# A change to a kernel

A Trainium2 kernel in raw Bass. Each change is traced through the code before it is run; then its result is given, and at the end why.

## The inputs

From the reference program:

~~~python
D_MODEL = 1024
BATCH = 1
SEQ = 256
DEPTH = 2
CHUNK = 64
N_A_LAYERS = max(1, DEPTH // 2)
N_B_LAYERS = DEPTH - N_A_LAYERS
N_HEADS = 16
HEAD_DIM = D_MODEL // N_HEADS
Q_BLOCK = 128
CONV_K = 31
N_EXPERTS = 16
N_GROUPS = 4
EXPERTS_PER_GROUP = N_EXPERTS // N_GROUPS
TOP_K = 2
D_EXPERT = D_MODEL
MOE_BLOCK = 256
ALPHA = (2.0 * DEPTH) ** 0.25
BETA = (8.0 * DEPTH) ** -0.25
LN_EPS = 1e-5
kernel_name = "yoco_conformer_fox_grouped_moe_deepnorm"
_drawn_inputs = setup_inputs
def setup_inputs(seed: int = 0) -> dict:
    key = jax.random.key(seed)
    ks = jax.random.split(key, 32)
    D, H, F, E = D_MODEL, N_HEADS, D_EXPERT, N_EXPERTS
    f32 = jnp.float32
    def nrm(i, shape, scale):
        return jax.random.normal(ks[i], shape, f32) * scale
    w_kvf = jnp.concatenate([
        nrm(20, (D, D), D ** -0.5),
        nrm(21, (D, D), BETA * D ** -0.5),
        nrm(22, (D, H), 0.1 * D ** -0.5)], axis=1)
    return {
        "x": nrm(0, (BATCH, SEQ, D), 1.0),
        "c": nrm(1, (BATCH, D), 1.0),
        "w_ada": nrm(2, (DEPTH, D, 6 * D), 0.1 * D ** -0.5),
        "b_ada": nrm(3, (DEPTH, 6 * D), 0.01),
        "ln_mix_g": 1.0 + nrm(4, (DEPTH, D), 0.02),
        "ln_mix_b": nrm(5, (DEPTH, D), 0.02),
        "ln_ffn_g": 1.0 + nrm(6, (DEPTH, D), 0.02),
        "ln_ffn_b": nrm(7, (DEPTH, D), 0.02),
        "w_pw1": nrm(8, (N_A_LAYERS, D, 2 * D), D ** -0.5),
        "b_pw1": nrm(9, (N_A_LAYERS, 2 * D), 0.01),
        "w_dw": nrm(10, (N_A_LAYERS, CONV_K, 1, D), CONV_K ** -0.5),
        "b_dw": nrm(11, (N_A_LAYERS, D), 0.01),
        "conv_ln_g": 1.0 + nrm(12, (N_A_LAYERS, D), 0.02),
        "conv_ln_b": nrm(13, (N_A_LAYERS, D), 0.02),
        "w_pw2": nrm(14, (N_A_LAYERS, D, D), BETA * D ** -0.5),
        "b_pw2": nrm(15, (N_A_LAYERS, D), 0.01),
        "w_ada_kv": nrm(16, (D, 2 * D), 0.1 * D ** -0.5),
        "b_ada_kv": nrm(17, (2 * D,), 0.01),
        "w_kvf": w_kvf,
        "b_f": 1.0 + 4.0 * jax.random.uniform(ks[23], (H,), f32),
        "w_q": nrm(24, (N_B_LAYERS, D, D), D ** -0.5),
        "w_o": nrm(25, (N_B_LAYERS, D, D), BETA * D ** -0.5),
        "router_w": nrm(26, (D, E), D ** -0.5),
        "router_b": nrm(27, (E,), 0.01),
        "w_gate": nrm(28, (DEPTH, E, D, F), D ** -0.5),
        "w_up": nrm(29, (DEPTH, E, D, F), D ** -0.5),
        "w_down": nrm(30, (DEPTH, E, F, D), BETA * F ** -0.5),
    }
def setup_inputs(seed=0):
    import zlib
    import numpy as np
    out = dict(_drawn_inputs(seed))
    spreads = {}
    factors = {'b_pw1': 3.617, 'conv_ln_g': 3.615, 'b_ada_kv': 4.046}
    for name, (base, spread) in spreads.items():
        noise = np.random.default_rng([zlib.crc32(name.encode()), seed]).standard_normal(out[name].shape)
        drawn = base * np.exp(spread * noise) if base else spread * noise
        out[name] = __import__('jax').numpy.asarray(drawn.astype(out[name].dtype))
    for name, factor in factors.items():
        out[name] = (out[name] * factor).astype(out[name].dtype)
    return out
~~~

## The kernel

This version passes the check below. Parts that the changes do not touch are left out, as marked.

~~~python
import collections
import math
from contextlib import ExitStack
import concourse.bass as bass
from concourse import mybir
F32 = mybir.dt.float32
I32 = mybir.dt.int32
ALU = mybir.AluOpType
ACT = mybir.ActivationFunctionType
AX = mybir.AxisListType
P = 128
BANK = 512
SLOTS = 32
STRIPS = 4
# ... lines 15 to 17 left out
def trunk_kernel(nc, x, c, w_ada, b_ada, ln_mix_g, ln_mix_b, ln_ffn_g, ln_ffn_b,
# ... lines 19 to 21 left out
    DEPTH, E, D, F = w_gate.shape
    SEQ = x.shape[1]
# ... lines 24 to 34 left out
    QUART = D // STRIPS
    NC = QUART // P
# ... lines 37 to 82 left out
        if index in BY_VECTOR:
# ... lines 84 to 103 left out
    down_h = w_down.rearrange("l e (h q p c) f -> (l e) h p q c f", h=2, p=P, c=NC)
    ctx = ExitStack()
    with ctx:
        def sb(name, shape, dt=F32):
            return ctx.enter_context(nc.sbuf_tensor(name, shape, dt))
        def sem(name):
            return ctx.enter_context(nc.semaphore(name))
# ... lines 111 to 113 left out
        xs = sb("xs", [P, TT, D])
# ... lines 115 to 125 left out
        before = sb("before", [P, P])
# ... lines 127 to 146 left out
        r_p = sb("r_p", [P, TT, E])
        r_rk = sb("r_rk", [P, 2 * GROUPS, PER])
        r_sel = sb("r_sel", [P, TT, E])
        r_gs = sb("r_gs", [P, TT, GROUPS])
        r_gr = sb("r_gr", [P, TT, GROUPS])
        r_w = sb("r_w", [P, TT, E])
        r_wn = sb("r_wn", [P, TT, E])
        r_s = sb("r_s", [P, TT])
        r_n = sb("r_n", [P, E])
        r_start = sb("r_start", [P, E])
        place = [sb(f"place{i}", [P, TT]) for i in range(2)]
        late = [sb(f"late{i}", [P, TT]) for i in range(2)]
        share = [sb(f"share{i}", [P, TT]) for i in range(2)]
        blocks_i = sb("blocks_i", [1, E], I32)
        at = [0]
        def part(n, **kw):
            a = work[:, at[0]:at[0] + n]
# ... lines 164 to 169 stand in the diff
        hhT_all = part(MOST * QUART)
        hhT = part(QUART, to="p (c s) -> p c s", c=NC)
        yb = part(QUART)
        G = part(TT * SLOTS, to="p (t s) -> p t s", t=TT)
        GW = [part(TT * P, to="p (t r s) -> p t r s", t=TT, r=STRIPS) for _ in range(2)]
        GWT = part(SEQ)
        r_over = part(E * SEQ // SLOTS, to="p (e m) -> p e m", e=E)
        r_before = part(E * E, to="p (e f) -> p e f", e=E)
        r_hit = part(TT * E, to="p (t e) -> p t e", t=TT)
        r_pos = part(TT * E, to="p (t e) -> p t e", t=TT)
        r_ge = part(2 * GROUPS * PER * PER, to="p (r i j) -> p r i j", i=PER, j=PER)
        r_gt = part(2 * GROUPS * PER * PER, to="p (r i j) -> p r i j", i=PER, j=PER)
        g2b = part(QUART)
        assert at[0] <= 7168 + KD * SEQ - EXTRA * KH * D
        spare = work[:, 7168 + KD * SEQ - KH * D:7168 + KD * SEQ]
        parts = work[:, 0:2 * SEQ].rearrange("p (b t) -> p b t", b=2)
        at[0] = 0
        U = part(KD * (SEQ + PAD + 1), to="p (k t) -> p k t", k=KD)
        CV = part(KD * SEQ, to="p (k t) -> p k t", k=KD)
        colrows = part(D)
        brow = part(D)
        SG = part(2 * SEQ, to="p (b t) -> p b t", b=2)
        crstd = part(SEQ)
        taps4 = CV[:, KD - 1, :].rearrange("p (g k m) -> p g k m", g=4, k=KD)
        at[0] = 0
        KT = part(KD * SEQ, to="p (k t) -> p k t", k=KD)
        QT = part(KD * SEQ, to="p (k t) -> p k t", k=KD)
        V = part(TT * D, to="p (t d) -> p t d", t=TT)
        fparts = part(2 * SEQ, to="p (b t) -> p b t", b=2)
        part(2 * 2 * HEADS)
        fz, fe = (part(TT * HEADS, to="p (t h) -> p t h", t=TT) for _ in range(2))
# ... lines 201 to 206 stand in the diff
        rT = xs[:, :, :].rearrange("p t d -> p (t d)").rearrange("p (k t) -> p k t", k=KD)
        at[0] = 3 * KD * SEQ
        ltok = part(TT * HEADS, to="p (t h) -> p t h", t=TT)
        rmax, nmax, rsum, rinv = (part(2 * HEADS, to="p (i s) -> p i s", i=PAIRS) for _ in range(4))
        PRT = [hflat[:, 4 * 3 * P:5 * 3 * P], part(3 * P)]
        assert at[0] <= 7168 - SEQ
        def diagonal(i, s):
            return (QT, KT)[s // 2][:, i, (s % 2) * P:(s % 2 + 1) * P]
        PS = ctx.enter_context(nc.psum_tensor("PS", [P, 8, BANK], F32))
        B_GATE, B_UP, B_Y, B_M = 4, 5, 6, 7
        gate_ps, up_ps, X_ps, XT_ps = (PS[:, b, 0:QUART] for b in (4, 5, 6, 7))
        hhT_ps, y_ps, GWT_ps = (PS[:, b, QUART:2 * QUART] for b in (4, 7, 6))
        def sums(t, s):
            at = QUART * (STRIPS * t + s) if STRIPS == 2 else BANK * s + QUART * t
            return PS[:, at // BANK, at % BANK:at % BANK + QUART]
        landed = [sem(f"landed{i}") for i in range(RING + EXTRA)]
        half_free = sem("half_free")
# ... lines 224 to 278 left out
        z_ready = sem("z_ready")
        y_ready = sem("y_ready")
        y_read = sem("y_read")
        ln_var = sem("ln_var")
        ln_sd = sem("ln_sd")
        logits_parted = sem("logits_parted")
        parts_copied = sem("parts_copied")
        parts_kept = sem("parts_kept")
        logits_done = sem("logits_done")
        lmax_ready = sem("lmax_ready")
        lexp_ready = sem("lexp_ready")
        sel_ready = sem("sel_ready")
        pos_done = sem("pos_done")
        routed = sem("routed")
        G_built = sem("G_built")
        GW_built = sem("GW_built")
        X_summed = sem("X_summed")
# ... lines 296 to 301 stand in the diff
        up_done = sem("up_done")
        sil_ready = sem("sil_ready")
        hh_ready = sem("hh_ready")
        hh_turned = sem("hh_turned")
        hhT_kept = sem("hhT_kept")
        hhT_copied = sem("hhT_copied")
        GW_turned = sem("GW_turned")
        GWT_copied = sem("GWT_copied")
        down_half = sem("down_half")
        down_done = sem("down_done")
        none_pending = sem("none_pending")
        G_begun = sem("G_begun")
        GW_begun = sem("GW_begun")
        moved_on = sem("moved_on")
        late_on = sem("late_on")
        combined = sem("combined")
        counted = sem("counted")
# ... lines 319 to 360 left out
        def sums_chunks(t, h):
            tile = PS[:, 2 * h:2 * h + 2, QUART * t:QUART * (t + 1)]
# ... lines 363 to 378 left out
        block = ctx.enter_context(nc.Block())
        @block.sync
        def _(sp):
            def load(index, source):
# ... lines 383 to 395 left out
                else:
                    where = where.rearrange("p (q c f) -> p q c f", q=source.shape[1], c=NC)
                sp.dma_start(where, source).then_inc(landed[home[index]], 16)
            def load_wide(index, w):
                for j in range(ADA_G):
                    load(index + j, w[j])
            def load_pair(index, w):
                for h in range(2):
                    load(index + h, w[h])
            def load_experts(index, l):
                for e in range(E):
                    for m, w in enumerate((gate_h, up_h, down_h)):
                        for h in range(2):
                            load(index + 6 * e + 2 * m + h, w[l * E + e, h])
# ... lines 410 to 426 left out
        def _(pool):
# ... lines 428 to 471 left out
            for i, f in enumerate(CONV_PE):
                for q in range(4):
                    last = pool.tensor_tensor(stacks(i)[:, q], lane[:, :].unsqueeze(1).to_broadcast([P, FOURS, 32]),
                                              taps4[:, q, f, :].unsqueeze(2).to_broadcast([P, FOURS, 32]), ALU.mult)
# ... lines 476 to 485 left out
            def affine(to, gain, offset, scale, shift):
                pool.tensor_tensor(acol[:, to, 0, :], lncol[:, gain, :], mcol[:, scale[0], scale[1], :], ALU.mult).then_inc(acol_part, 1)
                pool.tensor_tensor(acol[:, to, 1, :], lncol[:, offset, :], mcol[:, scale[0], scale[1], :], ALU.mult).then_inc(acol_part, 1)
# ... lines 489 to 494 left out
            def pass_tiles_on(l):
                pool.wait_ge(routed, l + 1)
                for e in range(E):
                    if e == 2 and l == 0:
                        pool.wait_ge(col_copied, 3)
                    blocks = pool.value_load(blocks_i[0:1, e:e + 1], min_val=1, max_val=SEQ // SLOTS)
                    pool.reg_add(n_pool, n_pool, blocks)
                    n = pool.snap(n_pool)
                    for used in (gate_half, gate_done, up_half, up_done, down_half, down_done):
                        pool.wait_ge(used, n)
                        pool.sem_inc(expert_free, 1)
            n_pool = ctx.enter_context(pool.register("blocks_pool"))
            pool.reg_mov(n_pool, 0)
# ... lines 508 to 515 left out
        def _(act):
            def load_rows(row, src):
                act.dma_start(rows[row:row + src.shape[0], :], src).then_inc(rows_in, 16)
            for t in range(TT):
                act.dma_start(xs[:, t, :], x[0, t * P:(t + 1) * P, :]).then_inc(x_in, 16)
            act.wait_ge(c_in, 16)
            act.activation(cact[:, :], cact[:, :], ACT.Silu).then_inc(c_acted, 1)
# ... lines 523 to 548 left out
            def copy_cols(bank, first, end):
# ... lines 550 to 552 left out
                act.activation(mcol[:, first:end, :, :].rearrange("p r v k -> p (r v k)").rearrange("p (r q j) -> p j q r", q=4, j=4),
                               PS[:, bank, 0:16 * n].rearrange("p (j q r) -> p j q r", j=4, q=4), ACT.Copy).then_inc(col_copied, 1)
            def keep_g2(l):
                act.wait_ge(g2_spread, l + 1)
                act.activation(g2b, PS[:, (7, 6)[l], BANK - QUART:BANK], ACT.Copy).then_inc(g2_kept, 1)
            norms = [0]
            def layer_norm_root(*columns_of):
                l, of_moe = divmod(norms[0] // TT, 2)
                if not of_moe:
                    act.wait_ge(y_ready, l + 1)
                    for t in range(TT):
                        act.activation(hs[:, t, :], PS[:, 2 * t:2 * t + 2, :].rearrange("p b n -> p (b n)"),
                                       ACT.Copy).then_inc(y_read, 1)
# ... lines 566 to 569 left out
                if norms[0] < 2 * TT * DEPTH:
# ... lines 571 to 576 left out
                    for t in range(TT):
                        act.activation(chunks(hs, t)[:, 1], by_chunk(xs[:, t, :])[:, 1], ACT.Identity, bias=negm[:, t:t + 1],
# ... lines 579 to 582 left out
            def moe(l):
                def residual_T(chunks_of, done):
                    for k in chunks_of:
                        last = act.activation(rT[:, k, :], PS[:, k // 2, (k % 2) * SEQ:(k % 2 + 1) * SEQ], ACT.Identity,
                                              bias=rescol[:, 2 + l, k:k + 1], scale=rescol[:, l, k:k + 1])
                    last.then_inc(done, 1)
                residual_T(range(2), rT_begun)
                act.wait_ge(logits_parted, 2 * l + 1)
                act.activation(parts[:, 0, :], PS[:, B_GATE, 0:SEQ], ACT.Copy).then_inc(parts_kept, 1)
                act.wait_ge(lmax_ready, l + 1)
                act.activation(r_ex[:, :, :], r_ex[:, :, :], ACT.Exp).then_inc(lexp_ready, 1)
                residual_T(range(2, KD), rT_ready)
                act.activation(warm[:, :], cact[:, 0:1], ACT.Silu)
                def take_x(n):
                    act.wait_ge(X_summed, n + l)
                    act.activation(Xg, X_ps, ACT.Copy).then_inc(X_copied, 1)
                def hidden_of(n, j):
                    act.wait_ge(gate_done, n)
                    act.activation(hh, gate_ps, ACT.Silu).then_inc(sil_ready, 1)
# ... lines 602 to 607 stand in the diff
                    act.activation(hhT.rearrange("p c s -> p (c s)"), hhT_all[:, bass.ds(j * QUART, QUART)],
                                   ACT.Copy).then_inc(hhT_copied, 1)
                act.wait_ge(routed, l + 1)
                take_x(act.snap(n_act) + 1)
                for e in range(E):
# ... lines 613 to 626 stand in the diff
            act.activation(colv[:, :, :], PS[:, 6, 0:KD * 40].rearrange("p (k r) -> p k r", r=40)[:, :, 0:NROWS],
                           ACT.Copy).then_inc(cols_copied, 1)
            copy_cols(5, 1, 2)
            act.wait_ge(col_copied, 1)
            copy_hT(mcol[:, 1, 1, :], mcol[:, 1, 0, :])
            def copy_taps():
                act.wait_ge(taps_spread, 1)
                spread4 = PS[:, 7, 0:4 * 64].rearrange("p (g k m) -> p g k m", g=4, k=KD)
                act.activation(taps4[:, :, :, 0:FOURS - 1], spread4[:, :, :, 0:FOURS - 1], ACT.Copy).then_inc(taps_copied, 1)
                act.activation(taps4[0:96, :, :, FOURS - 1:FOURS], spread4[0:96, :, :, FOURS - 1:FOURS],
                               ACT.Copy).then_inc(taps_copied, 1)
            act.wait_ge(cols_copied, 1)
            for f in range(KD):
                act.wait_ge(u_mm, f + 1)
                if f >= 2:
                    act.wait_ge(u_ready, f - 1)
                act.activation(SG[:, f % 2, :], PS[:, f % 4, SEQ:2 * SEQ], ACT.Sigmoid,
# ... lines 644 to 646 left out
                if f == 4:
                    act.wait_ge(lncol_done, 1)
                    norm_cols = PS[:, 5, 0:64].rearrange("p (j h v) -> p j h v", j=4, h=2)
                    act.activation(lncol[:, :, :].rearrange("p v (h j) -> p j h v", h=2), norm_cols, ACT.Copy)
                    act.activation(rescol[:, :, :].rearrange("p v (h j) -> p j h v", h=2), norm_cols[:, :, :, 0:4], ACT.Copy,
                                   scale=ALPHA).then_inc(lncol_in, 1)
            def take_shifted(n):
# ... lines 654 to 656 left out
                act.activation(shifted(n), PS[:, 5 + n % 3, 0:SHIFTED], ACT.Copy).then_inc(shift_copied, 1)
# ... lines 658 to 673 left out
            for k in range(KD):
                act.wait_ge(cnorm_ready, k + 1)
                act.activation(hT[:, k, :], CV[:, k, :], ACT.Silu, bias=colv[:, k, ROW_LNB:ROW_LNB + 1],
# ... lines 677 to 682 left out
            for b in range(4):
                act.wait_ge(k_done, 1)
                act.activation(KT[:, 2 * b:2 * b + 2, :], PS[:, b, :].rearrange("p (k t) -> p k t", k=2),
                               ACT.Copy).then_inc(k_copied, 1)
            copy_cols(1, 4, 5)
            for kk in range(2):
                act.wait_ge(f_parted, kk + 1)
                act.activation(fparts[:, kk, :], PS[:, 2 + kk, 0:SEQ], ACT.Copy).then_inc(f_kept, 1)
# ... lines 691 to 695 left out
            def take_q(i):
                act.wait_ge(q_done, i + 1)
                act.activation(QT[:, i, :], PS[:, (i + 1) % 2, SEQ:2 * SEQ], ACT.Copy,
# ... lines 699 to 710 left out
            def take_pT(i):
# ... lines 712 to 714 left out
                act.activation(PRT[1], PS[:, 3, 0:3 * P], ACT.Copy).then_inc(pT_copied, 1)
            def take_o(i):
                act.wait_ge(o_done, i + 1)
                act.activation(QT[:, i, :], PS[:, i % 2, 0:SEQ], ACT.Copy).then_inc(o_copied, 1)
# ... lines 719 to 734 left out
            for t in range(TT):
                act.wait_ge(x_done, t + 1)
                act.dma_start(out[0, t * P:(t + 1) * P, :], xs[:, t, :]).then_inc(out_done, 16)
            act.wait_ge(out_done, 16 * TT)
        @block.tensor
        def _(pe):
# ... lines 741 to 796 left out
            def spread_g2(l):
                for q in range(STRIPS):
                    s, first, row = 2 + q // 2, QUART * (q % 2), 32 * (2 + q // 2) + 3 * l + 3
                    last = pe.matmul(PS[32 * q:32 * q + 32, (7, 6)[l], BANK - QUART:BANK],
                                     ident[32 * s:32 * s + 32, row:row + 1].to_broadcast([32, 32]),
                                     rows[32 * s:32 * s + 32, first:first + QUART], start=True, stop=True,
# ... lines 803 to 876 left out
            def moe(index, l):
# ... lines 878 to 893 left out
                def residual():
                    pe.wait_ge(rT_ready, l + 1)
                    for t in range(TT):
                        for k in range(KD):
                            for half in range(2):
                                of = slice(64 * half, 64 * half + 64)
                                bank, at = 2 * (k // KH) + half, QUART * t + k % KH
                                pe.matmul(PS[:, bank, at:at + QUART - 3:KH], rT[of, k, t * P:(t + 1) * P], ident[of, of],
# ... lines 902 to 916 left out
                def sum_x(n):
                    pe.wait_ge(G_built, n + l)
                    for t in range(TT):
                        for q in range(STRIPS):
                            last = pe.matmul(X_ps[SLOTS * q:SLOTS * (q + 1), :], G[:, t, :],
                                             hs[:, t, q * QUART:(q + 1) * QUART], start=(t == 0),
                                             stop=(t == TT - 1), tile_position=(0, SLOTS * q),
                                             skip_group_check=True)
                            if t == q == 0:
                                behind(last)
                    last.then_inc(X_summed, 1)
                def turn_x(n):
                    pe.wait_ge(X_copied, n + l)
                    for cc in range(NC):
                        last = pe.transpose(XT_ps[:, cc * P:(cc + 1) * P], Xg[:, cc * P:(cc + 1) * P], ident[:, :])
                    last.then_inc(X_turned, 1)
                def strips(load, h, rows, dst, signal):
                    arrived(load + h)
                    for kk in range(KH):
                        q, cc = divmod(KH * h + kk, NC)
                        for s in range(STRIPS):
                            last = pe.matmul(dst[SLOTS * s:SLOTS * (s + 1), :], rows[:, cc, SLOTS * q:SLOTS * (q + 1)],
                                             quarter(load + h, kk, KH)[:, QUART * s:QUART * (s + 1)],
                                             start=(h == 0 and kk == 0), stop=(h == 1 and kk == KH - 1),
                                             tile_position=(0, SLOTS * s), skip_group_check=True)
                    last.then_inc(signal, 1)
                def turn_hh(n):
                    pe.wait_ge(hh_ready, n)
                    columns = hh.rearrange("s (p c) -> s c p", c=NC)
                    for cc in range(NC):
                        last = pe.transpose(hhT_ps[:, cc * P:(cc + 1) * P], columns[:, cc, :], ident[:, :])
                    last.then_inc(hh_turned, 1)
# ... lines 949 to 958 left out
                        for s in range(STRIPS):
                            last = pe.matmul(sums(t, s),
                                      GWT[SLOTS * s:SLOTS * (s + 1), t * P:(t + 1) * P],
                                      yb[SLOTS * s:SLOTS * (s + 1), :], start=False,
                                      stop=(closes and t == TT - 1), tile_position=(SLOTS * s, 0),
                                      skip_group_check=True)
                            if closes and t == TT - 1:
                                last.then_inc(sums_done, 1)
                    if not closes:
                        last.then_inc(combined, 1)
                def hidden_of(n, load):
                    pe.wait_ge(XT_copied, n + l)
                    pe.wait_ge(hhT_kept, n)
                    strips(load, 0, XT, gate_ps, gate_half)
                    strips(load, 1, XT, gate_ps, gate_done)
                    strips(load + 2, 0, XT, up_ps, up_half)
                    strips(load + 2, 1, XT, up_ps, up_done)
# ... lines 976 to 981 stand in the diff
                    pe.wait_ge(hhT_copied, n)
                    pe.wait_ge(XT_copied, pe.snap(n_pe) + (l + 1))
                    strips(load + 4, 0, hhT, y_ps, down_half)
                    strips(load + 4, 1, hhT, y_ps, down_done)
                pe.wait_ge(routed, l + 1)
                pe.wait_ge(g2_kept, l + 1)
                sum_x(pe.snap(n_pe) + 1)
                turn_x(pe.snap(n_pe) + 1)
                for e in range(E):
                    blocks = pe.value_load(blocks_i[0:1, e:e + 1], min_val=1, max_val=MOST)
# ... lines 992 to 1000 stand in the diff
                        residual()
                    with pe.Fori(0, blocks):
                        result_of(pe.snap(m_pe) + 1, index + 6 * e)
                        pe.reg_add(m_pe, m_pe, 1)
# ... lines 1005 to 1010 stand in the diff
            ada_load(L_ADA0_G0, 0, 4)
            pe.wait_ge(consts, CONSTS)
            pe.wait_ge(x_in, 16 * TT)
            turn_h(lambda t, k: by_chunk(xs[:, t, :])[:, k // KH, k % KH, :])
            for j in range(1, ADA_G):
                if j == ADA_G - 1:
                    pe.wait_ge(colrows_in, COLROWS)
                    for k in range(KD):
                        last = pe.transpose(PS[:, 6, k * 40:k * 40 + NROWS], colrows[0:NROWS, k * P:(k + 1) * P],
                                            ident[0:NROWS, 0:NROWS])
                    last.then_inc(cols_turned, 1)
                ada_load(L_ADA0_G0, j, 4)
            pe.wait_ge(ada_added, 1)
            columns(5, 1, 2)
            for f in range(KD):
                if f == 2:
# ... lines 1027 to 1254 left out
        def _(dve):
# ... lines 1256 to 1261 left out
            def copy_hT(scale, shift, ready=None):
                if ready is not None:
                    dve.wait_ge(acol_ready, ready)
                for b in (1, 3):
                    dve.wait_ge(h_turned, 4 * turned[0] + b + 1)
                    for k in (2 * b, 2 * b + 1):
                        last = dve.tensor_scalar(hT[:, k, :], PS[:, b, (k % 2) * SEQ:(k % 2 + 1) * SEQ],
                                                 scale[:, k:k + 1], shift[:, k:k + 1], ALU.mult, ALU.add)
                    last.then_inc(hT_by_dve, 1)
                turned[0] += 1
            def add_ada(row, bank):
# ... lines 1273 to 1276 left out
                dve.scalar_tensor_tensor(out=rows[:, :], in0=PS[:, bank, :], scalar=lane[:, row:row + 1],
                                         in1=rows[:, :], op0=ALU.mult, op1=ALU.add).then_inc(ada_added, 1)
# ... lines 1279 to 1291 left out
            def keep_x(banks):
                x_of = lambda t: by_chunk(xs[:, t, :])
                with_row(banks[0], x_of, lambda t: chunks(hs, t), ALU.mult)
                with_row(banks[1], x_of, x_of, ALU.add)
            def close_sublayer(ada_next=None, done=None):
# ... lines 1297 to 1304 left out
                else:
                    row = spread_banks(4)
                    for t in range(TT):
                        dve.wait_ge(y_read, TT * l + t + 1)
                        last = dve.tensor_tensor(hs[:, t, :], hs[:, t, :], row, ALU.mult)
                    last.then_inc(spread_used, 1)
                    dve.wait_ge(spread_used, spreads[0])
                    for t in range(TT):
                        last = dve.scalar_tensor_tensor(out=xs[:, t, :], in0=xs[:, t, :], scalar=ALPHA, in1=hs[:, t, :],
                                                        op0=ALU.mult, op1=ALU.add)
                    link(last)
                    for t in range(TT):
                        for q in range(2):
                            last = dve.bn_stats(stats[:, t, q, :], xs[:, t, q * BANK:(q + 1) * BANK])
# ... lines 1319 to 1326 left out
                if done is None:
                    dve.scalar_tensor_tensor(out=negm[:, :], in0=mv[:, :, 0], scalar=-1.0, in1=rstd[:, :],
                                             op0=ALU.mult, op1=ALU.mult).then_inc(shift_ready, 1)
                    if of_moe:
                        for t in range(TT):
                            dve.tensor_scalar(hs_chunks(t, 0), sums_chunks(t, 0), mv[:, t, 0:1], rstd[:, t:t + 1],
                                              ALU.subtract, ALU.mult).then_inc(h_ready, 1)
                        return
                    for t in range(TT):
                        dve.tensor_scalar(chunks(hs, t)[:, 0], by_chunk(xs[:, t, :])[:, 0], mv[:, t, 0:1], rstd[:, t:t + 1],
                                          ALU.subtract, ALU.mult).then_inc(h_ready, 1)
                    return
                for t in range(TT):
                    last = dve.tensor_scalar(xs[:, t, :].rearrange("p (b n) -> p b n", b=STRIPS),
                                             PS[:, 0:STRIPS, QUART * t:QUART * (t + 1)], mv[:, t, 0:1], rstd[:, t:t + 1],
                                             ALU.subtract, ALU.mult)
                link(last)
                row = spread_banks(6)
                for t in range(TT):
                    last = dve.tensor_tensor(xs[:, t, :], xs[:, t, :], row, ALU.mult)
                last.then_inc(spread_used, 1)
                dve.wait_ge(spread_used, spreads[0])
                with_row(4, lambda t: xs[:, t, :], lambda t: xs[:, t, :], ALU.add, done)
            def ranks(rank, values, rows):
# ... lines 1351 to 1355 left out
                link(dve.tensor_tensor(r_ge[:, 0:rows], r_ge[:, 0:rows],
                                       lower[:, :, :].unsqueeze(1).to_broadcast([P, rows, n, n]), ALU.mult))
                link(dve.tensor_tensor(r_ge[:, 0:rows], r_ge[:, 0:rows], r_gt[:, 0:rows], ALU.max))
                link(dve.tensor_reduce(rank, r_ge[:, 0:rows], AX.X, ALU.add))
            def moe(l):
# ... lines 1361 to 1372 left out
                link(dve.tensor_tensor(r_p[:, :, :], r_ex[:, :, :], r_s[:, :].unsqueeze(2).to_broadcast([P, TT, E]), ALU.mult))
# ... lines 1374 to 1378 left out
                link(dve.tensor_tensor(wg, pg, selg, ALU.mult))
# ... lines 1380 to 1383 left out
                dve.tensor_tensor(selg, selg, gb, ALU.mult).then_inc(sel_ready, 1)
                link(dve.tensor_tensor(wg, wg, gb, ALU.mult))
                link(dve.tensor_reduce(r_s[:, :], r_w[:, :, :], AX.X, ALU.add))
                link(dve.reciprocal(r_s[:, :], r_s[:, :]))
                link(dve.tensor_tensor(r_wn[:, :, 0:E], r_w[:, :, :], r_s[:, :].unsqueeze(2).to_broadcast([P, TT, E]), ALU.mult))
# ... lines 1389 to 1392 left out
                if l == 0:
                    dve.sem_inc(yb_copied, 1)
                    dve.sem_inc(GWT_copied, 1)
                    dve.sem_inc(hhT_kept, 1)
# ... lines 1397 to 1402 left out
                link(dve.tensor_tensor(r_before[:, :, :], ahead[:, :, :],
                                       r_n[:, :].unsqueeze(1).to_broadcast([P, E, E]), ALU.mult))
# ... lines 1405 to 1409 left out
                link(dve.tensor_tensor(r_pos[:, :, :], r_pos[:, :, :], r_sel[:, :, :], ALU.mult))
# ... lines 1411 to 1422 left out
                        last = dve.scalar_tensor_tensor(out=G[:, t, :], in0=slots[:, :], scalar=place[1][:, t:t + 1],
                                                        in1=G[:, t, :], op0=ALU.is_equal, op1=ALU.add)
                    last.then_inc(G_built, 1)
                def build_GW(n):
                    every = slots[:, :].unsqueeze(1).to_broadcast([P, STRIPS, SLOTS])
                    for i in range(2):
                        for t in range(TT):
                            last = dve.tensor_scalar(GW[i][:, t, :, :], every, late[i][:, t:t + 1], share[i][:, t:t + 1],
                                                     ALU.is_equal, ALU.mult)
                    last.then_inc(GW_begun, 1)
                    dve.wait_ge(GW_begun, n + l)
                    dve.tensor_tensor(GW[0], GW[0], GW[1], ALU.add).then_inc(GW_built, 1)
                def take_xT(n):
                    dve.wait_ge(X_turned, n + l)
                    to = XT.rearrange("p c (q s) -> p c q s", q=STRIPS)
                    over = [acol[:, (OF_FFN0, OF_FFN1)[l], i, :].rearrange("p (q c) -> p c q", c=NC).unsqueeze(3).to_broadcast([P, NC, STRIPS, SLOTS])
                            for i in range(2)]
# ... lines 1440 to 1451 stand in the diff
                    take_xT(n + 1)
                def result_of(n):
                    for i in range(2):
                        last = dve.tensor_scalar(late[i][:, :], late[i][:, :], float(SLOTS), None, ALU.subtract)
                    last.then_inc(late_on, 1)
                    dve.wait_ge(GW_turned, n)
                    dve.wait_ge(combined, n)
                    dve.tensor_copy(GWT, GWT_ps).then_inc(GWT_copied, 1)
                    dve.wait_ge(late_on, n)
                    build_GW(n + 1)
                    dve.wait_ge(down_done, n)
                    dve.tensor_tensor(yb, y_ps, g2b, ALU.mult).then_inc(yb_copied, 1)
                build_G(dve.snap(n_dve) + 1)
                dve.tensor_tensor(r_hit[:, :, :], r_pos[:, :, :],
                                  place[0][:, :].unsqueeze(2).to_broadcast([P, TT, E]), ALU.is_equal).then_inc(weighed, 1)
                dve.wait_ge(weighed, WEIGHED * l + 1)
                dve.tensor_tensor(r_hit[:, :, :], r_hit[:, :, :], r_wn[:, :, :], ALU.mult).then_inc(weighed, 1)
                dve.wait_ge(weighed, WEIGHED * l + 2)
                dve.tensor_reduce(share[0][:, :], r_hit[:, :, :], AX.X, ALU.add).then_inc(weighed, 1)
                dve.tensor_tensor(r_wn[:, :, :], r_wn[:, :, :], r_hit[:, :, :], ALU.subtract).then_inc(weighed, 1)
                dve.wait_ge(weighed, WEIGHED * l + 4)
                dve.tensor_reduce(share[1][:, :], r_wn[:, :, :], AX.X, ALU.add).then_inc(weighed, 1)
                for i in range(2):
                    dve.tensor_copy(late[i][:, :], place[i][:, :]).then_inc(weighed, 1)
                dve.wait_ge(weighed, WEIGHED * (l + 1))
                take_xT(dve.snap(n_dve) + 1)
                if l == 0:
                    add_ada(ROW_KV, 0)
# ... lines 1480 to 1493 stand in the diff
            link(dve.memset(U[:, :, PAD + SEQ:PAD + SEQ + 1], 0.0))
            dve.memset(taps4[96:P, :, :, FOURS - 1:FOURS], 0.0).then_inc(taps_zeroed, 1)
            dve.wait_ge(consts, CONSTS)
            dve.wait_ge(rows_in, ROWS)
            add_ada(1, 4)
            dve.wait_ge(col_copied, 1)
            copy_hT(mcol[:, 1, 1, :], mcol[:, 1, 0, :])
            dve.wait_ge(cols_copied, 1)
            tap_done = {}
            for step, f, *taps in DVE_STEPS:
                if step == "u":
                    dve.wait_ge(sig_ready, f + 1)
                    dve.scalar_tensor_tensor(out=U[:, f, PAD:PAD + SEQ], in0=PS[:, f % 4, 0:SEQ],
                                             scalar=colv[:, f, ROW_BA:ROW_BA + 1], in1=SG[:, f % 2, :],
                                             op0=ALU.add, op1=ALU.mult).then_inc(u_ready, 1)
                    continue
                first, count = taps
                if step == "two sums":
                    beside = SG[:, 0, :]
                    for j in range(first, first + count):
# ... lines 1514 to 1516 left out
                        dve.scalar_tensor_tensor(out=CV[:, f, :], in0=U[:, f, j:j + SEQ], scalar=colv[:, f, j:j + 1],
                                                 in1=CV[:, f, :], op0=ALU.mult, op1=ALU.add).then_inc(dchain, 1)
                        chain[0] += 1
                        if j == first:
                            dve.tensor_scalar(beside, U[:, f, j + count:j + count + SEQ], colv[:, f, j + count:j + count + 1],
                                              None, ALU.mult).then_inc(dchain, 1)
                        else:
                            dve.wait_ge(dchain, beside_done)
                            dve.scalar_tensor_tensor(out=beside, in0=U[:, f, j + count:j + count + SEQ],
                                                     scalar=colv[:, f, j + count:j + count + 1], in1=beside, op0=ALU.mult,
# ... lines 1527 to 1532 left out
                for i in range(count):
                    for fc, j0 in zip(f, first):
                        j = j0 + i
                        if j == 0:
                            dve.wait_ge(u_ready, fc + 1)
                            ins = dve.tensor_scalar(CV[:, fc, :], U[:, fc, 0:SEQ], colv[:, fc, 0:1],
                                                    colv[:, fc, ROW_BDW:ROW_BDW + 1], ALU.mult, ALU.add)
                        else:
                            dve.wait_ge(dchain, tap_done[fc])
                            ins = dve.scalar_tensor_tensor(out=CV[:, fc, :], in0=U[:, fc, j:j + SEQ],
                                                           scalar=colv[:, fc, j:j + 1], in1=CV[:, fc, :],
                                                           op0=ALU.mult, op1=ALU.add)
# ... lines 1545 to 1553 left out
            for k in range(KD):
                dve.scalar_tensor_tensor(out=CV[:, k, :], in0=PS[:, 7, 0:SEQ], scalar=-1.0 / D, in1=CV[:, k, :],
                                         op0=ALU.mult, op1=ALU.add).then_inc(cen_ready, 1)
# ... lines 1557 to 1559 left out
            for k in range(KD):
                dve.tensor_tensor(CV[:, k, :], CV[:, k, :], crstd, ALU.mult).then_inc(cnorm_ready, 1)
# ... lines 1562 to 1570 left out
            for k in range(KD):
# ... lines 1572 to 1574 left out
                for h in range(2):
                    part_of = slice(h * 2 * BANK, (h + 1) * 2 * BANK)
                    if k == 0:
                        last = dve.tensor_scalar(acc[:, part_of], weights[:, part_of], cact[:, 0:1], None, ALU.mult)
                    else:
                        dve.wait_ge(*made[h])
                        last = dve.scalar_tensor_tensor(out=acc[:, part_of], in0=weights[:, part_of], scalar=cact[:, k:k + 1],
                                                        in1=acc[:, part_of], op0=ALU.mult, op1=ALU.add)
# ... lines 1583 to 1603 left out
            link(dve.tensor_scalar(fe, fz, -1.0, None, ALU.mult))
# ... lines 1605 to 1610 left out
            for r in (0, HD):
                last = dve.tensor_scalar(nfc[r:r + HEADS, :], PS[r:r + HEADS, 3, 0:SEQ], -1.0, None, ALU.mult)
            last.then_inc(fcum_copied, 1)
            def row_max(i):
# ... lines 1615 to 1622 left out
                dve.tensor_scalar(nmax[:, i, :], rmax[:, i, :], -1.0, None, ALU.mult).then_inc(nmax_ready, 1)
            def diagonals(i):
                dve.wait_ge(exp_done, i + 1)
                link(dve.reciprocal(rinv[:, i, :], rsum[:, i, :]))
                for n in range(4):
                    last = dve.tensor_scalar(diagonal(i, n), ident[:, :], rinv[:, i, n:n + 1], None, ALU.mult)
# ... lines 1629 to 1664 left out
~~~

## The check

Each version is built for the chip and then run in the instruction-level simulator with its race detector on. The run must end, and the outputs must be finite and agree with the reference within bounds. A version can fail by a data race, a semaphore race, a deadlock, NaN or inf, wrong values, a read of memory that it has not written, or a refusal by the build. The simulator fills memory that was never written with NaN and refuses most reads of bytes that still belong to an earlier tile. The race detector takes semaphore waits and drains, with what follows from them, as order. Queue order serves between TensorE's matmuls and transposes, except in the row-tile case below; on another engine it does not order a compute instruction's write after an earlier compute instruction's read, whatever the distance. It also counts as data races, when nothing orders them, two engines on one PSUM bank and 32-partition quadrant, reads included; two matmuls from different row tiles of one tiling mode into one bank and quadrant; and two Pool instructions in which different Q7 cores both read or both write the same 16 partitions, the cores being counted from each operand's start partition. A wait on an engine's compute instruction covers its earlier compute instructions. Most reads of SBUF or PSUM bytes last written under another tensor's name are refused, padding included.

## Change 1, to the kernel above

~~~diff
--- before.py
+++ after.py
@@ -164,6 +164,7 @@
             at[0] += n
             return a.rearrange(kw["to"], **{k: v for k, v in kw.items() if k != "to"}) if kw else a
         Xg = part(QUART)
+        XU = Xg.rearrange("p (c s) -> p c s", c=NC)
         XT = part(QUART, to="p (c s) -> p c s", c=NC)
         hh = part(QUART)
         MOST = SEQ // SLOTS
@@ -201,6 +202,7 @@
         at[0] = 7168 - SEQ
         nfc = part(SEQ)
         hflat = hs[:, :, :].rearrange("p t d -> p (t d)")
+        XT_all = xs[:, :, :].rearrange("p t d -> p (t d)")
         PAIRS = HEADS // 2
         PR = hflat[:, 0:4 * 3 * P].rearrange("p (b r n) -> p b r n", b=2, r=2)
         acc = QT.rearrange("p k t -> p (k t)")
@@ -296,6 +298,8 @@
         X_copied = sem("X_copied")
         X_turned = sem("X_turned")
         XT_copied = sem("XT_copied")
+        XT_kept = sem("XT_kept")
+        XU_ready = sem("XU_ready")
         gate_half = sem("gate_half")
         gate_done = sem("gate_done")
         up_half = sem("up_half")
@@ -602,6 +606,18 @@
                     take_x(n + 1)
                     act.wait_ge(hh_turned, n)
                     act.activation(hhT_all[:, bass.ds(j * QUART, QUART)], hhT_ps, ACT.Copy).then_inc(hhT_kept, 1)
+                def gated(n, j):
+                    act.wait_ge(XT_copied, n + l)
+                    act.activation(XT_all[:, bass.ds(j * QUART, QUART)], XT.rearrange("p c s -> p (c s)"), ACT.Copy).then_inc(XT_kept, 1)
+                    act.wait_ge(gate_done, n)
+                    act.activation(hhT_all[:, bass.ds(j * QUART, QUART)], gate_ps, ACT.Silu).then_inc(sil_ready, 1)
+                    take_x(n + 1)
+                def raised(last, j, every):
+                    act.wait_ge(up_done, last)
+                    act.wait_ge(X_turned, every + (l + 1))
+                    act.activation(Xg, XT_all[:, bass.ds(j * QUART, QUART)], ACT.Copy).then_inc(XU_ready, 1)
+                    act.wait_ge(hh_turned, last + 1)
+                    act.activation(hhT_all[:, bass.ds(j * QUART, QUART)], hhT_ps, ACT.Copy).then_inc(hhT_kept, 1)
                 def result_of(n, j):
                     act.wait_ge(hhT_kept, n + 1)
                     act.wait_ge(yb_copied, n)
@@ -613,14 +629,24 @@
                     blocks = act.value_load(blocks_i[0:1, e:e + 1], min_val=1, max_val=MOST)
                     if e == 1 and l == 0:
                         copy_cols(B_UP, ROW_KV, ROW_KV + 1)
-                    with act.Fori(0, blocks) as j:
-                        hidden_of(act.snap(n_act) + 1, j)
-                        act.reg_add(n_act, n_act, 1)
+                    if e < E - 1:
+                        with act.Fori(0, blocks) as j:
+                            hidden_of(act.snap(n_act) + 1, j)
+                            act.reg_add(n_act, n_act, 1)
+                    else:
+                        act.reg_add(u_act, n_act, 0)
+                        with act.Fori(0, blocks) as j:
+                            gated(act.snap(n_act) + 1, j)
+                            act.reg_add(n_act, n_act, 1)
+                        with act.Fori(0, blocks) as j:
+                            raised(act.snap(u_act), j, act.snap(n_act))
+                            act.reg_add(u_act, u_act, 1)
                     with act.Fori(0, blocks) as j:
                         result_of(act.snap(m_act) + 1, j)
                         act.reg_add(m_act, m_act, 1)
             n_act = ctx.enter_context(act.register("blocks_act"))
             act.reg_mov(n_act, 0)
+            u_act = ctx.enter_context(act.register("raised_act"))
             m_act = ctx.enter_context(act.register("results_act"))
             act.reg_mov(m_act, 0)
             act.wait_ge(cols_turned, 1)
@@ -976,6 +1002,21 @@
                     sum_x(n + 1)
                     turn_hh(n)
                     turn_x(n + 1)
+                def gated(last, load):
+                    pe.wait_ge(XT_copied, last + (l + 1))
+                    pe.wait_ge(hhT_kept, last + 1)
+                    pe.wait_ge(sil_ready, last)
+                    strips(load, 0, XT, gate_ps, gate_half)
+                    strips(load, 1, XT, gate_ps, gate_done)
+                    sum_x(last + 2)
+                    turn_x(last + 2)
+                def raised(n, load, kept, every):
+                    pe.wait_ge(XU_ready, kept)
+                    strips(load + 2, 0, XU, up_ps, up_half)
+                    strips(load + 2, 1, XU, up_ps, up_done)
+                    pe.wait_ge(hhT_kept, n)
+                    pe.wait_ge(sil_ready, every)
+                    turn_hh(n)
                 def result_of(n, load):
                     turn_gw(n)
                     combine(n)
@@ -992,9 +1033,19 @@
                     if e == 1 and l == 0:
                         columns(B_UP, ROW_KV, ROW_KV + 1)
                         pe.wait_ge(col_copied, 3)
-                    with pe.Fori(0, blocks):
-                        hidden_of(pe.snap(n_pe) + 1, index + 6 * e)
-                        pe.reg_add(n_pe, n_pe, 1)
+                    if e < E - 1:
+                        with pe.Fori(0, blocks):
+                            hidden_of(pe.snap(n_pe) + 1, index + 6 * e)
+                            pe.reg_add(n_pe, n_pe, 1)
+                    else:
+                        pe.reg_add(u_pe, n_pe, 0)
+                        with pe.Fori(0, blocks):
+                            gated(pe.snap(n_pe), index + 6 * e)
+                            pe.reg_add(n_pe, n_pe, 1)
+                        with pe.Fori(0, blocks):
+                            raised(pe.snap(u_pe) + 1, index + 6 * e, pe.snap(k_pe) + 1, pe.snap(n_pe))
+                            pe.reg_add(u_pe, u_pe, 1)
+                            pe.reg_add(k_pe, k_pe, 1)
                     if e == 0:
                         if l == 0:
                             pe.wait_ge(ada_added, 4)
@@ -1005,6 +1056,9 @@
                 combine(pe.snap(m_pe) + 1, closes=True)
             n_pe = ctx.enter_context(pe.register("blocks_pe"))
             pe.reg_mov(n_pe, 0)
+            u_pe = ctx.enter_context(pe.register("raised_pe"))
+            k_pe = ctx.enter_context(pe.register("kept_pe"))
+            pe.reg_mov(k_pe, 0)
             m_pe = ctx.enter_context(pe.register("results_pe"))
             pe.reg_mov(m_pe, 0)
             pe.wait_ge(c_acted, 1)
@@ -1440,12 +1494,17 @@
                     dve.tensor_tensor(to, XT_ps.rearrange("p (c q s) -> p c q s", c=NC, q=STRIPS), over[0], ALU.mult).then_inc(XT_begun, 1)
                     dve.wait_ge(XT_begun, n + l)
                     dve.tensor_tensor(to, to, over[1], ALU.add).then_inc(XT_copied, 1)
-                def hidden_of(n):
+                def next_block(n):
                     for i in range(2):
                         last = dve.tensor_scalar(place[i][:, :], place[i][:, :], float(SLOTS), None, ALU.subtract)
                     last.then_inc(moved_on, 1)
                     dve.wait_ge(moved_on, n)
                     build_G(n + 1)
+                def raised(n, j):
+                    dve.wait_ge(up_done, n)
+                    dve.tensor_tensor(hh, hhT_all[:, bass.ds(j * QUART, QUART)], up_ps, ALU.mult).then_inc(hh_ready, 1)
+                def hidden_of(n):
+                    next_block(n)
                     dve.wait_ge(up_done, n)
                     dve.wait_ge(sil_ready, n)
                     dve.tensor_tensor(hh, hh, up_ps, ALU.mult).then_inc(hh_ready, 1)
@@ -1480,14 +1539,29 @@
                 build_GW(dve.snap(m_dve) + 1)
                 for e in range(E):
                     blocks = dve.value_load(blocks_i[0:1, e:e + 1], min_val=1, max_val=MOST)
-                    with dve.Fori(0, blocks):
-                        hidden_of(dve.snap(n_dve) + 1)
-                        dve.reg_add(n_dve, n_dve, 1)
+                    if e < E - 1:
+                        with dve.Fori(0, blocks):
+                            hidden_of(dve.snap(n_dve) + 1)
+                            dve.reg_add(n_dve, n_dve, 1)
+                    else:
+                        dve.reg_add(u_dve, n_dve, 0)
+                        with dve.Fori(0, blocks):
+                            next_block(dve.snap(n_dve) + 1)
+                            dve.wait_ge(XT_kept, dve.snap(k_dve) + 1)
+                            take_xT(dve.snap(n_dve) + 2)
+                            dve.reg_add(n_dve, n_dve, 1)
+                            dve.reg_add(k_dve, k_dve, 1)
+                        with dve.Fori(0, blocks) as j:
+                            raised(dve.snap(u_dve) + 1, j)
+                            dve.reg_add(u_dve, u_dve, 1)
                     with dve.Fori(0, blocks):
                         result_of(dve.snap(m_dve) + 1)
                         dve.reg_add(m_dve, m_dve, 1)
             n_dve = ctx.enter_context(dve.register("blocks_dve"))
             dve.reg_mov(n_dve, 0)
+            u_dve = ctx.enter_context(dve.register("raised_dve"))
+            k_dve = ctx.enter_context(dve.register("kept_dve"))
+            dve.reg_mov(k_dve, 0)
             m_dve = ctx.enter_context(dve.register("results_dve"))
             dve.reg_mov(m_dve, 0)
             dve.memset(U[:, :, 0:PAD], 0.0)
~~~

### Trace

1. The diff in order.
 - `XU` is a [P, NC, P] view of `Xg`. `XT_all` is a flat view of `xs`. `XT_kept` and `XU_ready` are new semaphores.
 - ACT adds `gated` and `raised`. The last expert runs two loops over its blocks. The register `u_act` is new.
 - PE adds `gated` and `raised` on banks 4 to 7, with the same split and registers `u_pe`, `k_pe`.
 - DVE splits `next_block` out of `hidden_of`, adds `raised`, and runs two loops with `u_dve`, `k_dve`.

2. Shapes. SEQ=256 gives TT=2 and MOST=256//32=8; QUART=256, NC=2. `XT_all` needs 8·256=2048 columns, and `xs` has TT·D=2048. `XU` is 2 by 128. ACT copies SBUF to SBUF, and DVE's new multiply takes one PSUM input, `up_ps`, and one SBUF input. Both are legal.

3. Does storing XT in `xs` destroy live data? `rT` is the same memory, read by PE's `residual()` at e == 0. ACT's first `XT_all` write comes at e=15, behind `act.wait_ge(XT_copied, n + l)`. DVE's `take_xT` waited on `X_turned` from PE, issued after the residual. TensorE matmuls complete in program order, as the Trainium skill's TensorE page states, so those reads are over. The slot is written under the name `xs` before ACT reads it back. Closed.

4. Does DVE overwrite XT too early? `take_xT(dve.snap(n_dve) + 2)` follows `dve.wait_ge(XT_kept, dve.snap(k_dve) + 1)`, covering ACT's copy. Its own `X_turned` wait covers PE's gate strips, which precede `turn_x`. With n0 blocks before expert 15, the first trip waits `X_turned` >= n0+2+l, the value of PE's `turn_x(last + 2)`. The counts agree.

5. G and X. `next_block(n)` builds G for n+1. The earlier G reads ended before the prior `X_turned` that DVE waited for. ACT's `take_x(n + 1)` waits for `X_summed`, which follows the preceding transpose of `Xg` on PE. Closed.

6. Semaphore levels for `hhT_kept`. DVE does `dve.sem_inc(hhT_kept, 1)` once, at l == 0. Each ordinary block adds one by ACT's copy of `hhT_ps`. After n0 blocks the level is n0+1. The old wait for block n is `pe.wait_ge(hhT_kept, n)`, met by n-1 completed blocks plus the seed.

7. First trip of PE's gate loop: `last = n_pe = n0`. `pe.wait_ge(hhT_kept, last + 1)` asks n0+1, which is present. `sil_ready` >= n0 is present. Gate strips run, then `sum_x(n0+2)` and `turn_x(n0+2)`. ACT copies XT, writes the Silu into `hhT_all` and copies X. It does not increment `hhT_kept`. PE then makes n_pe = n0+1.

8. Second trip, if blocks >= 2: `last = n0+1`, so the wait asks `hhT_kept` >= n0+2. Who can supply it? The printed ACT increments are in `hidden_of`, which does not run for expert 15, and in `raised`, after its gate loop. ACT's second `gated` waits `gate_done` >= n0+2, which PE issues only after this very wait. DVE supplies none either. PE holds on `hhT_kept` while ACT holds on `gate_done`: a closed cycle. With n0=20 the level stays 21 and PE asks 22. A middle trip or the eighth is never reached.

9. Is a second trip reached? `blocks` comes from routing, at least 1 and at most 8, with 32 tokens a block. 256 tokens times TOP_K=2 over 16 experts average 32 assignments each, right at the border. Expert 15 needs 33 or more in one of two layers. `router_b` is scaled 0.01, so it barely biases this. `conv_ln_g` times 3.615 ahead of a Silu gives the tokens a shared component that spreads expert counts before routing. The exact count cannot be read from the code, but exceeding 32 in at least one layer is more likely than not.

10. The case of one block: does the rest hold? ACT `raised` waits `up_done` >= n0 and `X_turned` >= n0+1+l+1, the final gate-loop transpose, then writes `Xg`. PE waits `XU_ready` >= k+1 and runs the up strips. DVE waits `up_done` and reads `hhT_all`. Its missing direct `sil_ready` wait is closed through ACT's later `XU_ready` and PE's wait on it.

11. Later up trips, were they reached: ACT waits for the prior `up_done` before overwriting `Xg`, and for the prior `hh_turned` before that trip ends. The latter implies DVE finished with `up_ps`, so the next `XU_ready` also protects bank 5. PE's `pe.wait_ge(hhT_kept, n)` and `pe.wait_ge(sil_ready, every)` protect bank 4 from ACT's reads. ACT's overwrite of the stored gate follows `hh_turned`, hence `hh_ready`, hence DVE's read.

12. Reuse of `hhT_all` slot 0 from the previous expert: ACT's earlier copy into `hhT` posts `hhT_copied`, PE waits on it in `result_of`, and ACT's new write waits on a later `gate_done`. Closed. `result_of` still finds `hhT_kept` at N+1 and `XT_copied` at N+1+l.

13. Weighing. Buffers, banks and new counters close. The fault is the per-trip `hhT_kept` requirement in a loop that never raises that semaphore. It is certain on every schedule once expert 15 has two blocks, and absent when both layers give it one. The forecast is a hang in the last expert's gate loop, with the unprinted block count as the main doubt.

Verdict before the run: it deadlocks (chance of passing: 27 in 100).

### Result

The version deadlocked.

~~~text
DeadlockException: Deadlock detected!
simulate(): machine quiescent with 7 timeline(s) still parked — deadlock:
  Core 0: ACT waits for PE, PE waits for ACT.
  The program has branches, so an instruction said to be still to come may never run.
  Core 0: ACT is stuck at I-14210 (FusedRegOps, just before kernel.py:613): gate_done (Sem189) is 22 and must be >= 23. PE I-7182 (Matmult, kernel.py:964) adds 1 on each pass of its loop, and PE is stuck in that loop at I-7149; 16 more instructions would add to it.
  Core 0: PE is stuck at I-7149 (EventSemaphore, just before kernel.py:964): hhT_kept (Sem195) is 22 and must be >= 23. ACT I-2555 (Activation, kernel.py:620) would add 1, but comes 14 instructions after I-14210, where ACT is stuck; 16 more instructions would add to it.
  Core 0: DVE is stuck at I-12471 (TensorTensor, kernel.py:1494): X_turned (Sem184) is 23 and must be >= 24. PE I-7196 (Matmult, kernel.py:957) adds 1 on each pass of its loop, and PE is stuck in that loop at I-7149; 17 more instructions would add to it.
  Core 0: PL is stuck at I-960 (EventSemaphore, just after kernel.py:504): gate_half (Sem188) is 22 and must be >= 23. PE I-7165 (Matmult, kernel.py:964) adds 1 on each pass of its loop, and PE is stuck in that loop at I-7149; 16 more instructions would add to it.
  Core 0: SP is stuck at I-291 (DMACopy, kernel.py:402): expert_free (Sem111) is 90 and must be >= 91. PL I-960 (EventSemaphore, just after kernel.py:504) would add 1, but PL is stuck at it; 101 more instructions would add to it.
~~~

## Trying a fix

Step 8 found it. The printed numbers put n0 at 21: PE, with `last` = 22, asks `hhT_kept` for 23 and finds 22; ACT needs PE's 23rd `gate_done`. Hoisting the wait keeps bank 4's entry guard; `sil_ready` covers later trips.

~~~diff
--- before.py
+++ after.py
@@ -1005,5 +1005,4 @@
                 def gated(last, load):
                     pe.wait_ge(XT_copied, last + (l + 1))
-                    pe.wait_ge(hhT_kept, last + 1)
                     pe.wait_ge(sil_ready, last)
                     strips(load, 0, XT, gate_ps, gate_half)
@@ -1040,4 +1039,5 @@
                     else:
                         pe.reg_add(u_pe, n_pe, 0)
+                        pe.wait_ge(hhT_kept, pe.snap(n_pe) + 1)
                         with pe.Fori(0, blocks):
                             gated(pe.snap(n_pe), index + 6 * e)
~~~

Before the loop `hhT_kept` reaches n0+1, so the hoisted wait ends. Each later gate trip waits for the preceding Silu, the only other reader of bank 4 there. The raise loop still asks n0+1, n0+2 and so on, and supplies them itself. The multi-trip path has not run yet, so a race over `Xg`, `xs` or `hhT_all` may show; the `X_turned`, `XT_kept` and `hh_turned` waits appear to order them. Chance of passing: 86 in 100.

The patched version passed the check.

The run confirms that with the patch the last expert's loops end, without race or wrong value; the patched version was not run on a chip. The patch cures the fault and gives up no part of the change. Of the counts that PE's raise loop asks for, n0+1 is already there before the loop; ACT's earlier raise trips supply only the later ones. By the printed lines, deleting the wait would likely serve too, untested: `pe.wait_ge(hhT_copied, n)` in the preceding `result_of` already follows ACT's `hhT_kept` copies.

## Why change 1 failed

The rule comes from the code: a wait inside a loop must not need an increment that comes only after that loop. Before the change, `hidden_of` raised `hhT_kept` on every trip, so the growing target was met. A chip would hang as well: the Trainium skill's page on debugging hangs names unsatisfiable semaphore waits as a cause. No chip run was made.

The trace in hindsight. Step 8 decided it. Its "With n0=20" was an example; the run had 21 earlier blocks.

Step 9 rested on a guess about the routed load. The failing run settles that doubt: expert 15 has at least two blocks in the first layer, since DVE already asks for an `X_turned` of 24 = 21 + 3 + 0, its second trip's value. The patched version keeps the storage and bank handshakes that steps 3 to 5 and 10 to 12 closed, and it passed.

To carry over. When one loop is split into two, check each wait whose target grows per trip: the increment that used to meet it may now sit in the second loop, so run the first loop with real counts until the increments already there are used up, which here is on its second trip.
